# A change to a kernel

A Trainium2 kernel in Tile. Each change is traced through the code before it is run; then its result is given, and at the end why.

## The inputs

From the reference program:

~~~python
D_MODEL = 1024
BATCH = 1
SEQ = 256
DEPTH = 2
EPS = 1e-6
MLA_HEADS = 8
MLA_Q_LORA = 256
MLA_KV_LORA = 128
MLA_NOPE = 128
MLA_ROPE = 64
MLA_V = 128
MLA_QK = MLA_NOPE + MLA_ROPE
MLA_IN = MLA_Q_LORA + MLA_KV_LORA + MLA_ROPE
ROPE_THETA = 10000.0
Q_BLOCK = 128
MLSTM_HEADS = 8
MLSTM_V = D_MODEL // MLSTM_HEADS
MLSTM_QK = MLSTM_V // 2
MLSTM_QK_TOT = MLSTM_HEADS * MLSTM_QK
MLSTM_V_TOT = MLSTM_HEADS * MLSTM_V
MLSTM_IN = 2 * MLSTM_QK_TOT + MLSTM_V_TOT + D_MODEL + 2 * MLSTM_HEADS
MLSTM_CHUNK = 64
CONV_W = 4
GATE_CAP = 15.0
D_FF = 7 * D_MODEL // 2
N_EXPERTS = 8
TOP_K = 2
N_EVEN = (DEPTH + 1) // 2
N_ODD = DEPTH // 2
kernel_name = 'hybrid_mla_mlstm_moe_trunk'
~~~

The reference program's inputs, by name, type and shape:

~~~text
x: float32 [1, 256, 1024]
positions: int32 [1, 256]
norm_mix: float32 [2, 1024]
norm_ffn: float32 [2, 1024]
final_norm: float32 [1024]
mla_w_in: float32 [1, 1024, 448]
mla_q_norm: float32 [1, 256]
mla_w_qb: float32 [1, 256, 1536]
mla_kv_norm: float32 [1, 128]
mla_w_kvb: float32 [1, 128, 2048]
mla_w_out: float32 [1, 1024, 1024]
mlstm_w_in: float32 [1, 1024, 3088]
mlstm_conv_w: float32 [1, 4, 1024]
mlstm_conv_b: float32 [1, 1024]
mlstm_gate_b: float32 [1, 16]
mlstm_head_norm: float32 [1, 1024]
mlstm_w_out: float32 [1, 1024, 1024]
ffn_w_gate: float32 [1, 1024, 3584]
ffn_w_up: float32 [1, 1024, 3584]
ffn_w_down: float32 [1, 3584, 1024]
moe_router: float32 [1, 1024, 8]
moe_w_gate: float32 [1, 8, 1024, 3584]
moe_w_up: float32 [1, 8, 1024, 3584]
moe_w_down: float32 [1, 8, 3584, 1024]
~~~

## The kernel

This version passes the check below. Parts that the changes do not touch are left out, as marked.

~~~python
from contextlib import ExitStack
from functools import partial
import numpy as np
import concourse.bass as bass
import concourse.tile as tile
from concourse import mybir
from concourse.masks import make_identity
from concourse._compat import with_exitstack
F32 = mybir.dt.float32
F32R = mybir.dt.float32r
BF16 = mybir.dt.bfloat16
I32 = mybir.dt.int32
AF = mybir.ActivationFunctionType
OP = mybir.AluOpType
AX = mybir.AxisListType
P = 128
S = 256
NT = S // P
D = 1024
KB = D // P
EPS = 1e-6
HEADS = 8
Q_LORA, KV_LORA, NOPE, ROPE, VD = 256, 128, 128, 64, 128
QK = NOPE + ROPE
MLA_IN = Q_LORA + KV_LORA + ROPE
DFF = 3584
NCH = DFF // 512
NE = 8
MASKED = -1e30
SHIFT = 1000.0
TWO_PI = 6.283185307179586
NB_RAW = 9
NB_HI = 4
NB_LO = 4
AHEAD = 3
WARM1 = 8
WARM2 = 2
FIRST = 2
SECOND = 3
T_LAG = 2
START0 = 5
START1 = 1
START2 = 6
START3 = 2
START4 = 4
EARLY = (4, 0, 0), (4, 0, 1), (0, 0, 0), (0, 0, 1)
def _parts_of_two_pi():
    parts, rest = [], TWO_PI
    for bits in (8, 8, 8):
        m, e = np.frexp(rest)
        piece = float(np.ldexp(np.floor(m * 2**bits), e - bits))
        parts.append(piece)
        rest -= piece
    parts.append(float(np.float32(rest)))
    return parts
@with_exitstack
def trunk(ctx: ExitStack, tc: tile.TileContext, out, rope_inv, x, positions, norm_mix, norm_ffn,
          final_norm, mla_w_in, mla_q_norm, mla_w_qb, mla_kv_norm, mla_w_kvb, mla_w_out, mlstm_w_in,
          mlstm_conv_w, mlstm_conv_b, mlstm_gate_b, mlstm_head_norm, mlstm_w_out, ffn_w_gate,
          ffn_w_up, ffn_w_down, moe_router, moe_w_gate, moe_w_up, moe_w_down):
    nc = tc.nc
    one = ctx.enter_context(tc.tile_pool(name="one", bufs=1))
    weights = ctx.enter_context(tc.tile_pool(name="weights", bufs=1))
    big = ctx.enter_context(tc.tile_pool(name="big", bufs=1))
    work = ctx.enter_context(tc.tile_pool(name="work", bufs=2))
    psum = ctx.enter_context(tc.tile_pool(name="psum", bufs=1, space=bass.MemoryType.PSUM))
    count = [0]
    def uniq(name):
        count[0] += 1
        return f"{name}_{count[0]}"
    def const(shape, dtype, name):
        return one.tile(shape, dtype, name=name, tag=name)
    def bigt(shape, dtype, name):
        return big.tile(shape, dtype, name=uniq(name), tag="big", bufs=6)
    SHARED = {"lat": "hid", "qr": "act", "rope_u": "ye_hi", "rope_v": "ye_lo", "pr": "act", "pT": "hid",
              "conv": "hid", "qks": "act", "y": "hid",
              "pack0": "hT_hi", "pack1": "hT_lo", "pack2": "ye_hi", "pos_i": "oh", "pos_f": "oh", "ang": "ohT", "turns": "ohT",
              "rows": "hT_hi", "rb": "oh", "g_rows": "oh", "nM": "ye_hi", "gr": "ohT", "Mr": "ohT"}
    def tmp(shape, dtype, name):
        tag = SHARED.get(name, name)
        return work.tile(shape, dtype, name=uniq(name), tag=tag, bufs={"act": 3, "junk": 1}.get(tag, 2))
    def ps(tag, shape, dtype=F32):
        return psum.tile(shape, dtype, name=uniq("ps_" + tag), tag=tag, bufs=4)
    def load(src, shape, key=None):
        if key in early:
            return early.pop(key)
        n = int(np.prod(shape[1:]))
        t = weights.tile([P, 2048], F32, name=uniq("raw"), tag="raw", bufs=NB_RAW)
        v = t[:, :n]
        if len(shape) == 3:
            v = v.rearrange("p (k c) -> p k c", k=shape[1])
        nc.sync.dma_start(v, src)
        return v
    early = {}
    held = []
    def load_early(src, key):
        early[key] = bigt([P] + list(src.shape[1:]), F32, "early")
        nc.gpsimd.dma_start(early[key], src)
    class Stream:
        def __init__(self):
            self.items, self.ready, self.later, self.at = [], [], [], 0
        def piece(self, src, shape, use, after=None, key=None):
            raw = []
            def get(j):
                if not raw:
                    raw.append(load(src, shape, key))
                v = raw[0]
                return split(v[:, 2 * j:2 * j + 2] if shape[1] == 4 else v[:, j])
            self.items.append((lambda: get(0), lambda w: use(0, w), None))
            self.items.append((lambda: get(1), lambda w: use(1, w), after))
        def fill(self, upto):
            while len(self.ready) < upto and self.at + len(self.ready) < len(self.items):
                self.ready.append(self.items[self.at + len(self.ready)][0]())
        def soon(self, n, f):
            self.later.append([n, f])
        def run(self):
            while self.at < len(self.items):
                self.fill(AHEAD + 1)
                _, use, after = self.items[self.at]
                use(self.ready.pop(0))
                self.at += 1
                for entry in list(self.later):
                    entry[0] -= 1
                    if entry[0] == 0:
                        self.later.remove(entry)
                        entry[1]()
                if after:
                    after()
    def split(v, sub=nc.vector):
        shape = list(v.shape)
        n = int(np.prod(shape[1:]))
        hi = weights.tile([P, 1024], F32R, name=uniq("whi"), tag="whi", bufs=NB_HI)[:, :n]
        lo = weights.tile([P, 1024], F32R, name=uniq("wlo"), tag="wlo", bufs=NB_LO)[:, :n]
        if len(shape) == 3:
            hi = hi.rearrange("p (k c) -> p k c", k=shape[1])
            lo = lo.rearrange("p (k c) -> p k c", k=shape[1])
        with ExitStack() as order:
            if held:
                for ins in held.pop(0):
                    order.enter_context(tc.issue_after(ins))
            nc.scalar.copy(hi, v)
            if sub:
                sub.tensor_sub(lo, v, hi.bitcast(F32))
        return hi, lo
    def mm3(o, l, r, start, stop):
        nc.tensor.matmul(o, l[0], r[0], start=start, stop=False)
        nc.tensor.matmul(o, l[0], r[1], start=False, stop=False)
        nc.tensor.matmul(o, l[1], r[0], start=False, stop=stop)
    def cols(w):
        return w.rearrange("(k p) c -> p k c", p=P)
# ... lines 151 to 156 left out
    PACKS = [("pack0", [(norm_mix[0:1].rearrange("l (b p) -> (l b) p", p=P), 8)]),
             ("pack1", [(mla_q_norm.rearrange("l (b p) -> (l b) p", p=P), 2), (mla_kv_norm, 1)]),
             ("pack2", [(norm_ffn.rearrange("l (b p) -> (l b) p", p=P), 16),
                        (norm_mix[1:2].rearrange("l (b p) -> (l b) p", p=P), 8),
                        (mlstm_conv_w.rearrange("o w (b p) -> (o w b) p", p=P), 32),
                        (mlstm_conv_b.rearrange("o (b p) -> (o b) p", p=P), 8),
                        (mlstm_head_norm.rearrange("o (b p) -> (o b) p", p=P), 8)])]
    NCOL = 83
    COL_MIX0, COL_Q, COL_KV, COL_FFN, COL_MIX1, COL_CW, COL_CB, COL_HN = 0, 8, 10, 11, 27, 35, 67, 75
    packs = []
    def load_pack(i, queue):
        name, parts = PACKS[i]
        n = sum(rows for _, rows in parts)
        pack = tmp([n, P], F32, name)
        at_row = 0
        for src, rows in parts:
            queue.dma_start(pack[at_row:at_row + rows], src)
            at_row += rows
        packs.append((pack, n))
    load_pack(0, nc.scalar)
    pos_i = tmp([NT, P], I32, "pos_i")
    nc.gpsimd.dma_start(pos_i, positions.rearrange("o (b p) -> (o b) p", p=P))
    inv = const([P, ROPE // 2], F32, "inv")
    nc.scalar.dma_start(inv, rope_inv.to_broadcast([P, ROPE // 2]))
# ... lines 181 to 188 left out
    nc.sync.dma_start(raw_g, cols(mlstm_w_in[0])[:, :, 3072:3088])
    wr = const([P, KB, NE], F32, "wr")
    nc.sync.dma_start(wr, cols(moe_router[0]))
    filler = const([P, 512], BF16, "filler")
    nc.vector.memset(filler, 1.0)
    def keep_warm(n):
        p = ps("b", [P, 512])
        for _ in range(n):
            nc.tensor.matmul(p, filler[:, :P], filler, start=True, stop=True)
# ... lines 198 to 219 left out
    slots = const([P, S], F32, "slots")
    nc.gpsimd.iota(slots, pattern=[[1, S]], base=-int(SHIFT), channel_multiplier=0,
                   allow_small_or_imprecise_dtypes=True)
    earlier = const([P, NE, NE], F32, "earlier")
    nc.gpsimd.memset(earlier, 1.0)
    nc.gpsimd.affine_select(out=earlier, in_=earlier, compare_op=OP.is_gt, fill=0.0, base=0,
                            pattern=[[1, NE], [-1, NE]], channel_multiplier=0)
    R = 32 + HEADS
    gg = const([P, NT, R], F32, "gg")
# ... lines 229 to 234 left out
    def to_columns(i, c0):
        pack, n = packs[i]
        p = ps("b", [P, n])
        nc.tensor.transpose(p, pack, ident[:n, :n])
        nc.vector.tensor_copy(col[:, c0:c0 + n], p)
    def gain(i):
        return col[:, i:i + 1]
    def rsqrt_steps(ssq, scales, name):
        n = ssq.shape[1]
        v = tmp([P, n], F32, name + "_v")
        y = tmp([P, n], F32, name + "_y")
# ... lines 246 to 252 left out
        if n <= NT:
            steps.append(partial(nc.vector.tensor_scalar, v, v, -0.5, None, op0=OP.mult))
        for _ in range(3):
            if n <= NT:
# ... lines 257 to 265 left out
    def rsqrt(ssq, scales, name):
        y, steps = rsqrt_steps(ssq, scales, name)
        for step in steps:
            step()
        return y
    def square_sum(src, acc):
        junk = tmp([P, 1024], BF16, "junk")[:, :int(np.prod(src.shape[1:]))]
        nc.scalar.activation(junk, src, AF.Square, accum_out=acc)
    class Turned:
        def __init__(self, gain0):
            self.gain0, self.p = gain0, {}
        def turn(self, b, h):
            for k in range(4 * h, 4 * h + 4):
                if b == 0 and k % 2 == 0:
                    self.p[k // 2] = ps("a", [P, 2, S])
                nc.tensor.transpose(self.p[k // 2][:, k % 2, b * P:(b + 1) * P], xs[:, b, k * P:(k + 1) * P], ident)
        def parts(self, h):
            if h == 0:
                self.pair = bigt([P, KB, S], F32R, "xT_hi"), bigt([P, KB, S], F32R, "xT_lo")
            for k in (4 * h, 4 * h + 2, 4 * h + 1, 4 * h + 3):
                last = gain_split(self.pair[0][:, k:k + 1], self.pair[1][:, k:k + 1], self.p[k // 2][:, k % 2:k % 2 + 1],
                           self.gain0 + k)
            held[:] = [[(), last], [(), held[-1] if held else (), last, last]][h]
        def done(self, b, h):
            if h == 1:
                for bb in range(NT):
                    self.turn(bb, b)
                self.parts(b)
            if (b, h) == (1, 1):
                self.ssq = tmp([P, NT], F32, "turned_s")
                for bb in range(NT):
                    square_sum(xs[:, bb], self.ssq[:, bb:bb + 1])
        def rsqrt(self, name):
            return rsqrt(self.ssq, [(0, NT, D)], name)
    def gain_split(hi, lo, t, i):
        n = t.shape[1]
        for j in range(n):
            first = nc.scalar.activation(hi[:, j], t[:, j], AF.Copy, scale=gain(i + j))
            second = nc.vector.scalar_tensor_tensor(lo[:, j], t[:, j], gain(i + j), hi[:, j].bitcast(F32),
                                                    op0=OP.mult, op1=OP.subtract)
        return first.ins, second.ins
    def tok(pair, k, b):
        return pair[0][:, k, b * P:(b + 1) * P], pair[1][:, k, b * P:(b + 1) * P]
    def at(pair, *idx):
        return pair[0][idx], pair[1][idx]
    def add_to_x(p, b, h):
        nc.vector.tensor_add(xs[:, b, h * 512:(h + 1) * 512], p, xs[:, b, h * 512:(h + 1) * 512])
    def in_order():
        return tc.manual_schedule(engines={nc.tensor.engine, nc.vector.engine, nc.scalar.engine})
    class Out:
        def __init__(self, w, done=None):
            self.w, self.done = w, done
            self.acc = {(b, h): ps("b", [P, 512]) for b in range(NT) for h in range(2)}
        def rows(self, i, pair, then=None):
            raw = load(cols(self.w)[:, 2 * i:2 * i + 2], [P, 2, D])
            wps = [split(raw[:, kk]) for kk in range(2)]
# ... lines 322 to 334 left out
    def rope_steps(dst, src, cb, sb, n, on=nc.vector):
        H = ROPE // 2
        cb = cb[:, None, :].to_broadcast([P, n, H])
        sb = sb[:, None, :].to_broadcast([P, n, H])
        steps = []
        for half, cu, cv, op in ((slice(0, H), cb, sb, on.tensor_sub), (slice(H, ROPE), sb, cb, on.tensor_add)):
            u = tmp([P, HEADS, H], F32, "rope_u")[:, :n]
            v = tmp([P, HEADS, H], F32, "rope_v")[:, :n]
            steps += [partial(on.tensor_mul, u, src[:, :, :H], cu),
                      partial(on.tensor_mul, v, src[:, :, H:], cv),
                      partial(op, dst[:, :, half], u, v)]
        return steps
    def rope(*args):
        for f in rope_steps(*args):
            f()
    first = ExitStack()
    first.enter_context(in_order())
    to_columns(0, 0)
    pos_f = tmp([NT, P], F32, "pos_f")
    nc.vector.tensor_copy(pos_f, pos_i)
    posp = ps("b", [P, NT])
    pos = const([P, NT], F32, "pos")
    ssq = tmp([P, NT], F32, "mix0_s")
    x_p = [ps("a", [P, 2, S]) for _ in range(KB // 2)]
    for b in range(NT):
# ... lines 360 to 362 left out
        if b == 0:
            nc.tensor.transpose(posp, pos_f, ident[:NT, :NT])
            nc.vector.tensor_copy(pos, posp)
        keep_warm((START1, START2)[b])
    ang = tmp([P, NT, ROPE // 2], F32, "ang")
    turns = tmp([P, NT, ROPE // 2], F32, "turns")
    magic = 1.5 * 2.0**23
    sin = const([P, NT, ROPE // 2], F32, "sin")
    cos = const([P, NT, ROPE // 2], F32, "cos")
    steps = [partial(nc.vector.tensor_scalar, ang[:, b], inv, pos[:, b:b + 1], None, op0=OP.mult) for b in range(NT)]
    steps += [partial(nc.vector.tensor_scalar, turns, ang, 1.0 / TWO_PI, magic, op0=OP.mult, op1=OP.add),
             partial(nc.vector.tensor_scalar, turns, turns, magic, None, op0=OP.subtract)]
    for part in _parts_of_two_pi():
        steps.append(partial(nc.vector.scalar_tensor_tensor, ang, turns, -part, ang, op0=OP.mult, op1=OP.add))
    steps += [partial(nc.vector.tensor_scalar, ang, ang, TWO_PI / 2, -TWO_PI / 2, op0=OP.min, op1=OP.max),
              partial(nc.vector.scalar_tensor_tensor, turns, ang, -1.0, ang, op0=OP.mult, op1=OP.max)]
    rx, more = rsqrt_steps(ssq, [(0, NT, D)], "mix0")
    steps += more
    def step(n=1):
        for _ in range(min(n, len(steps))):
            steps.pop(0)()
    aT = bigt([P, KB, S], F32R, "xT_hi"), bigt([P, KB, S], F32R, "xT_lo")
    def x_block(k):
        gain_split(aT[0][:, k:k + 1], aT[1][:, k:k + 1], x_p[k // 2][:, k % 2:k % 2 + 1], COL_MIX0 + k)
        step(2)
# ... lines 388 to 390 left out
    def in_split(i, sub=nc.vector):
        w = split(raw_in[i // 2][:, 2 * (i % 2):2 * (i % 2) + 2], sub)
        step(2)
        return w
    def in_products(i, w, b):
        for l, r in ((0, 0), (1, 0), (0, 1)):
            for kk in range(2):
                k = 2 * i + kk
                nc.tensor.matmul(proj[b][:, :MLA_IN], aT[l][:, k, b * P:(b + 1) * P], w[r][:, kk],
                                 start=k + l + r == 0, stop=k == KB - 1 and r == 1)
    def q_split(k, half, sub=nc.vector):
        return split(raw_qb[k][:, half * 4 * QK:(half + 1) * 4 * QK], sub)
    QSUB = nc.gpsimd, nc.gpsimd
    w_in = [in_split(0)]
    x_block(4)
    w_in.append(in_split(1))
    for k in (6, 5, 7):
        x_block(k)
    for i in range(2, 4):
        w_in.append(in_split(i, nc.gpsimd if i == 3 else nc.vector))
    for b in range(NT):
        in_products(0, w_in[0], b)
    to_columns(1, 8)
    wq_first = [q_split(0, 0, QSUB[0])]
    step(len(steps))
    nc.scalar.activation(sin, ang, AF.Sin)
    nc.scalar.activation(cos, turns, AF.Sin, scale=-1.0, bias=half_pi)
    for b in range(NT):
        in_products(1, w_in[1], b)
    wq_first.append(q_split(1, 0, QSUB[1]))
    for b in range(NT):
        in_products(2, w_in[2], b)
# ... lines 423 to 426 left out
    def lat_squares(b):
        square_sum(proj[b][:, :Q_LORA], ssq[:, b:b + 1])
        square_sum(proj[b][:, Q_LORA:Q_LORA + KV_LORA], ssq[:, NT + b:NT + b + 1])
    lat_p = [ps("a", [P, 2, S]) for _ in range(2)]
    lats = []
    for b in range(NT):
        in_products(3, w_in[3], b)
        lat = tmp([P, 512], F32, "lat")
        lats.append(lat)
        (nc.vector.tensor_copy, nc.scalar.copy)[b](lat[:, :MLA_IN], proj[b][:, :MLA_IN])
        if b == 0:
            lat_squares(b)
    for b in range(NT):
        lat = lats[b]
        nc.vector.tensor_copy(lat[:, 448:], proj[b][:, 384:448])
        for k in range(3):
            nc.tensor.transpose(lat_p[k % 2][:, k // 2, b * P:(b + 1) * P], lat[:, k * P:(k + 1) * P], ident)
        keep_warm((START3, START4)[b])
    by_two = [P, 2, NT]
    ssq2 = ssq.rearrange("p (a b) -> p a b", b=NT)
    r, more = rsqrt_steps(ssq, [(0, NT, Q_LORA), (NT, 2 * NT, KV_LORA)], "lat")
    r2 = r.rearrange("p (a b) -> p a b", b=NT)
    steps += [partial(nc.vector.tensor_mul, ssq2, ssq2, rx2[:, None, :].to_broadcast(by_two))] + more
# ... lines 450 to 458 left out
    def lat_block(k):
        gain_split(cT_hi[:, k:k + 1], cT_lo[:, k:k + 1], lat_p[k % 2][:, k // 2:k // 2 + 1], COL_Q + k)
# ... lines 461 to 467 left out
    def q_rotary(wq4, b):
        p = ps("a", [P, 4, ROPE])
        for k in range(2):
            mm3(p, tok(cT, k, b), at(wq4[k], slice(None), slice(None), slice(NOPE, QK)), k == 0, k == 1)
        return p
    def by_head(wq):
        return [tuple(w.rearrange("p (h c) -> p h c", h=4) for w in wk) for wk in wq]
    qr_first = [q_rotary(by_head(wq_first), b) for b in range(NT)]
    rows = tmp([P, 2, S], F32, "rows")
    rows_p = ps("b", [P, 2, S])
    for a in range(2):
        for b in range(NT):
            nc.tensor.matmul(rows_p[:, a, b * P:(b + 1) * P], r[:, 2 * a + b:2 * a + b + 1].to_broadcast([P, P]), ident,
                             start=True, stop=True)
    nc.scalar.activation(rows[:, 0], rows_p[:, 0], AF.Copy, scale=scale)
    nc.scalar.copy(rows[:, 1], rows_p[:, 1])
    first.close()
    to_columns(2, 11)
    rq = rows[:, 0][:, None, :].to_broadcast([P, 2, S])
    rkv = rows[:, 1][:, None, :].to_broadcast([P, 2, S])
    rot = bigt([P, HEADS // 2 + 2, S], F32, "rot")
    qrT, krT = rot[:, :HEADS // 2], rot[:, HEADS // 2:]
    nc.gpsimd.memset(krT, 0.0)
    def rotary_key():
        kr_p = ps("b", [P, S])
        for b in range(NT):
            kr = tmp([P, 2, ROPE], F32, "kr")
            cx = tmp([P, 2, ROPE // 2], F32, "cx")
            for i, table in enumerate((cos, sin)):
                nc.vector.tensor_scalar(cx[:, i], table[:, b], rx[:, b:b + 1], None, op0=OP.mult)
            rope(kr, lats[b][:, 384:].rearrange("p (n c) -> p n c", n=2), cx[:, 0], cx[:, 1], 2)
            nc.tensor.transpose(kr_p[:, b * P:(b + 1) * P], kr, ident)
        nc.scalar.copy(krT[:ROPE, 0], kr_p[:ROPE])
        nc.scalar.copy(krT[ROPE:, 1], kr_p[ROPE:])
    vt = bigt([P, NT, D], F32, "vt")
    probs, outs = [], []
    def attend(h, pr, q, k):
        s = ps("b", [P, 3, P])
        sf = s.rearrange("p a c -> p (a c)")
# ... lines 507 to 514 left out
        for b in range(NT):
            blk = slice(b, 2 * b + 1)
            nc.vector.tensor_reduce(nm[:, b:b + 1], s[:, blk], axis=AX.XY, op=OP.max, negate=True)
            nc.scalar.activation(pr[:, blk], s[:, blk], AF.Exp, bias=nm[:, b:b + 1], accum_out=sm[:, b:b + 1])
        nc.vector.reciprocal(sm, sm)
        for b in range(NT):
            blk = slice(b, 2 * b + 1)
            nc.vector.tensor_scalar(pr[:, blk], pr[:, blk], sm[:, b:b + 1], None, op0=OP.mult)
    def heads_out(h2):
        o = ps("a", [P, 2, S])
        for j in range(2):
            h = 2 * h2 + j
            t = ps("a", [P, 3, P])
            for i in range(3):
                nc.tensor.transpose(t[:, i], probs[h][:, i], ident)
            pT = tmp([P, 3, P], F32, "pT")
            nc.vector.tensor_copy(pT, t)
            nc.tensor.matmul(o[:, j], vt[:, 0, h * VD:(h + 1) * VD], pT[:, 0:2], start=True, stop=False)
            nc.tensor.matmul(o[:, j, P:], vt[:, 1, h * VD:(h + 1) * VD], pT[:, 2], start=False, stop=True)
        hi = tmp([P, 2, S], F32R, "hT_hi")
        lo = tmp([P, 2, S], F32R, "hT_lo")
        nc.scalar.copy(hi, o)
        nc.vector.tensor_sub(lo, o, hi.bitcast(F32))
        return hi, lo
    for half in range(2):
# ... lines 540 to 545 left out
        for b in range(NT):
            p = q_rotary(wq4, b) if half else qr_first[b]
            qr = tmp([P, 4, ROPE], F32, "qr")
            rope(qr, p, cq[:, b, 0], cq[:, b, 1], 4)
            qrs.append(qr)
        for h in range(hs, hs + 4, 2):
            p = ps("a", [P, 2, S])
# ... lines 553 to 570 left out
        for b in range(NT):
# ... lines 572 to 574 left out
            nc.scalar.copy(qrT[:, 2 * half:2 * half + 2, b * P:(b + 1) * P], t)
        pr4 = bigt([P, 4, 3, P], F32, "pr")
        for h in range(hs, hs + 4):
            if half and h % 2 == 0:
                outs.append(heads_out(h // 2 - 2))
            probs.append(pr4[:, h - hs])
            attend(h, probs[h], qT[:, h - hs], kT[:, h - hs])
    x_ffn = Turned(COL_FFN)
    out_mla = Out(mla_w_out[0], x_ffn.done)
    for h2 in range(HEADS // 2):
        if h2 >= 2:
            outs.append(heads_out(h2))
        if h2:
            out_mla.rows(h2 - 1, outs[h2 - 1])
    with in_order():
        out_mla.rows(HEADS // 2 - 1, outs[-1])
    class Chunk:
        def __init__(self, aT, r, nb, wg, wu, wd, c, down, before):
            self.nb, self.wd, self.c, self.down = nb, wd, c, down
            self.hid = []
            act = []
            for which, w in enumerate((wg, wu)):
                p = [ps("a", [P, 512]) for _ in range(nb)]
                for i in range(2):
                    raw = load(cols(w)[:, 4 * i:4 * i + 4, c * 512:(c + 1) * 512], [P, 4, 512])
                    for k2 in range(2):
                        wp = split(raw[:, 2 * k2:2 * k2 + 2])
                        for b in range(nb):
                            for kk in range(2):
                                k = 4 * i + 2 * k2 + kk
                                mm3(p[b], tok(aT, k, b), at(wp, slice(None), kk), k == 0, k == KB - 1)
                for b in range(nb):
                    if which == 0:
                        a = tmp([P, 512], F32, "act")
                        nc.scalar.activation(a, p[b], AF.Silu, scale=r[:, b:b + 1])
                        act.append(a)
                    else:
                        hid = tmp([P, 512], F32, "hid")
                        nc.vector.scalar_tensor_tensor(hid, p[b], r[:, b:b + 1], act[b], op0=OP.mult, op1=OP.mult)
                        self.hid.append(hid)
                if which == 0 and before:
                    before.transposed()
        def transposed(self, tags=("hT_hi", "hT_lo")):
            self.parts = parts = []
            for b in range(self.nb):
                t = ps("a", [P, 4, P])
                for j in range(4):
                    nc.tensor.transpose(t[:, j], self.hid[b][:, j * P:(j + 1) * P], ident)
                hi = tmp([P, 4, P], F32R, tags[0])
                lo = tmp([P, 4, P], F32R, tags[1])
                nc.scalar.copy(hi, t)
                nc.vector.tensor_sub(lo, t, hi.bitcast(F32))
                parts.append((hi, lo))
        def finish(self, i):
            k = 4 * self.c + 2 * i
            raw = load(cols(self.wd)[:, k:k + 2], [P, 2, D])
            self.down(self.c, i, self.parts, [split(raw[:, kk]) for kk in range(2)])
    aT = x_ffn.pair
    r = x_ffn.rsqrt("ffn0")
    acc_ffn = {}
    x_mix = Turned(COL_MIX1)
    def dense_down(c, i, parts, wps):
        final = c == NCH - 1 and i == 1
        order = [(kk, h, b) for kk in range(2) for h in range(2) for b in range(NT)]
        if final:
            order.sort(key=lambda o: o[1:])
        for kk, h, b in order:
            first = c == 0 and i + kk == 0
            if first:
                acc_ffn[b, h] = ps("b", [P, 512])
            mm3(acc_ffn[b, h], at(parts[b], slice(None), 2 * i + kk),
                at(wps[kk], slice(None), slice(h * 512, h * 512 + 512)), first, final and kk == 1)
            if final and kk == 1:
                add_to_x(acc_ffn[b, h], b, h)
                x_mix.done(b, h)
    last = None
    for c in range(NCH):
        ch = Chunk(aT, r, NT, ffn_w_gate[0], ffn_w_up[0], ffn_w_down[0], c, dense_down, last)
        if last:
            last.finish(0)
            if c == NCH - 1:
                ch.transposed(("ye_hi", "ye_lo"))
            last.finish(1)
        last = ch
    last.finish(0)
    with in_order():
        last.finish(1)
    aT = x_mix.pair
    w1 = mlstm_w_in[0]
    wg = weights.tile([P, KB, 2, 2 * HEADS], F32R, name=uniq("whi"), tag="whi", bufs=NB_HI)
    nc.scalar.copy(wg[:, :, 0], raw_g)
    nc.vector.tensor_sub(wg[:, :, 1], raw_g, wg[:, :, 0].bitcast(F32))
    qk = bigt([P, KB, S], F32, "qk")
    def by_channel(piece):
        p2 = [ps("a", [P, 2, S]) for _ in range(2)]
        for i in range(2):
            raw = load(cols(w1)[:, 4 * i:4 * i + 4, piece * 512:(piece + 1) * 512], [P, 4, 512])
            for k2 in range(2):
                wp = split(raw[:, 2 * k2:2 * k2 + 2])
                for j in range(4):
                    for kk in range(2):
                        k = 4 * i + 2 * k2 + kk
                        mm3(p2[j // 2][:, j % 2], at(wp, slice(None), kk, slice(j * P, (j + 1) * P)),
                            at(aT, slice(None), k), k == 0 and j % 2 == 0, k == KB - 1 and j % 2 == 1)
        return p2
    def convolved(c, p):
        src = tmp([P, S], F32, "qks")
        nc.vector.tensor_mul(src, p, rb)
        cv = tmp([P, S], F32, "conv")
        nc.scalar.activation(cv, src, AF.Identity, scale=gain(COL_CW + 3 * 8 + c), bias=gain(COL_CB + c))
        on = nc.vector
        for d in range(1, 4):
            on.scalar_tensor_tensor(cv[:, d:], src[:, :S - d], gain(COL_CW + (3 - d) * 8 + c), cv[:, d:],
                                    op0=OP.mult, op1=OP.add)
        nc.scalar.activation(qk[:, c], cv, AF.Silu)
    pq = by_channel(0)
    rx = x_mix.rsqrt("mix1")
    rb_p = ps("b", [P, S])
    for b in range(NT):
        nc.tensor.matmul(rb_p[:, b * P:(b + 1) * P], rx[:, b:b + 1].to_broadcast([P, P]), ident, start=True, stop=True)
    rb = tmp([P, S], F32, "rb")
    nc.scalar.copy(rb, rb_p)
    G = 2 * HEADS
    rows_p = ps("b", [2 * G, S])
    for k in range(KB):
        for n in range(2):
            nc.tensor.matmul(rows_p, wg[:, k].rearrange("p a c -> p (a c)"), aT[n][:, k],
                             start=k + n == 0, stop=k == KB - 1 and n == 1)
    g_rows = tmp([2 * G, S], F32, "g_rows")
    nc.vector.tensor_copy(g_rows, rows_p)
    gl = const([P, NT, G], F32, "gl")
    gates_p = ps("b", [P, NT, 2, G])
    for b in range(NT):
        nc.tensor.transpose(gates_p[:, b].rearrange("p a c -> p (a c)"), g_rows[:, b * P:(b + 1) * P], ident[:2 * G, :2 * G])
    nc.vector.tensor_copy(gl, gates_p[:, :, 0])
    nc.vector.tensor_add(gl, gl, gates_p[:, :, 1])
    for b in range(NT):
        nc.vector.scalar_tensor_tensor(gl[:, b], gl[:, b], rx[:, b:b + 1], gate_b, op0=OP.mult, op1=OP.add)
    nc.scalar.activation(gl, gl, AF.Tanh, scale=1.0 / 15.0)
    nc.vector.tensor_scalar(gl, gl, 15.0, None, op0=OP.mult)
    lf = const([P, NT, HEADS], F32, "lf")
    nc.scalar.activation(lf, gl[:, :, HEADS:], AF.Exp, scale=-1.0)
    nc.scalar.activation(lf, lf, AF.Ln, bias=1.0)
    Fp = ps("b", [P, NT, HEADS])
    nc.tensor.matmul(Fp[:, 0], upto, lf[:, 0], start=True, stop=True)
    nc.tensor.matmul(Fp[:, 1], ones, lf[:, 0], start=True, stop=False)
    nc.tensor.matmul(Fp[:, 1], upto, lf[:, 1], start=False, stop=True)
# ... lines 722 to 726 left out
    for b in range(NT):
        nc.tensor.transpose(gp[:, b * P:(b + 1) * P], gg[:, b], ident)
    gr = tmp([R, S], F32, "gr")
    nc.vector.tensor_copy(gr, gp)
    Mr = tmp([R, S], F32, "Mr")
    nc.vector.tensor_tensor_scan(Mr, gr, gr, 0.0, op0=OP.max, op1=OP.max)
    nM = tmp([R, 3, P], F32R, "nM")
    for blocks, src in ((slice(0, 2), Mr), (slice(2, 3), Mr[:, P:])):
        n = src.shape[1] // P
        src = src.rearrange("p (a c) -> p a c", a=n)
        nc.vector.tensor_scalar(nM[:, blocks], src, -1.0, None, op0=OP.mult)
        nc.vector.scalar_tensor_tensor(nM[32:, blocks], src[32:], -1.0, nM[32:, blocks].bitcast(F32),
                                       op0=OP.mult, op1=OP.subtract)
    Mp = ps("b", [P, NT, HEADS])
    for b in range(NT):
        nc.tensor.transpose(Mp[:, b], Mr[:HEADS, b * P:(b + 1) * P], ident[:HEADS, :HEADS])
    floor = const([P, NT, HEADS], F32, "floor")
    nc.vector.tensor_sub(floor, nF, Mp)
# ... lines 745 to 747 left out
    def by_token(c0):
        pv = [ps("a", [P, 512]) for _ in range(NT)]
        for i in range(2):
            raw = load(cols(w1)[:, 4 * i:4 * i + 4, c0:c0 + 512], [P, 4, 512])
            for k2 in range(2):
                wp = split(raw[:, 2 * k2:2 * k2 + 2])
                for b in range(NT):
                    for kk in range(2):
                        k = 4 * i + 2 * k2 + kk
                        mm3(pv[b], tok(aT, k, b), at(wp, slice(None), kk), k == 0, k == KB - 1)
        return pv
    vx = bigt([P, NT, HEADS, VD + 1], F32, "vx")
    nc.gpsimd.memset(vx[:, :, :, VD:], 1.0)
    for piece in range(2):
        pv = by_token(1024 + piece * 512)
        if piece == 0:
            for c in range(4):
                convolved(4 + c, pq[c // 2][:, c % 2])
        else:
            nc.scalar.activation(floor, floor, AF.Exp)
        for b in range(NT):
            nc.scalar.activation(vx[:, b, 4 * piece:4 * piece + 4, :VD], pv[b].rearrange("p (h c) -> p h c", h=4),
                                 AF.Copy, scale=rx[:, b:b + 1])
    wts = [bigt([P, 4, 3, P], F32, "wts") for _ in range(2)]
    for h in range(HEADS):
        e = ps("b", [P, 3, P])
        ef = e.rearrange("p a c -> p (a c)")
        nc.tensor.matmul(ef, identb, masks.rearrange("p a c -> p (a c)"), start=True, stop=False)
        nc.tensor.matmul(ef, pick[:, h:h + 1].to_broadcast([R, P]), nM.rearrange("p a c -> p (a c)"),
                         start=False, stop=True)
        ex = tmp([P, 3, P], F32, "pr")
        nc.scalar.activation(ex[:, 0:2], e[:, 0:2], AF.Exp, bias=gg[:, 0, h:h + 1])
        nc.scalar.activation(ex[:, 2], e[:, 2], AF.Exp, bias=gg[:, 1, h:h + 1])
        s = ps("b", [P, 3, P])
        part = slice((h % 2) * 64, (h % 2) * 64 + 64)
        qh, kh = qk[part, h // 2], qk[part, 4 + h // 2]
        nc.tensor.matmul(s[:, 0:2], kh[:, :P], qh, start=True, stop=True)
        nc.tensor.matmul(s[:, 2], kh[:, P:], qh[:, P:], start=True, stop=True)
        nc.vector.scalar_tensor_tensor(wts[h // 4][:, h % 4], s, 0.125, ex, op0=OP.mult, op1=OP.mult)
    hm = []
    den = tmp([P, NT * HEADS], F32, "den")
    hsq = tmp([P, NT * HEADS], F32, "hsq")
    for h in range(HEADS):
        wt = wts[h // 4][:, h % 4]
        n = ps("b", [P, NT, VD + 1])
        nc.tensor.matmul(n[:, 0], wt[:, 0], vx[:, 0, h], start=True, stop=True)
        nc.tensor.matmul(n[:, 1], wt[:, 1], vx[:, 0, h], start=True, stop=False)
        nc.tensor.matmul(n[:, 1], wt[:, 2], vx[:, 1, h], start=False, stop=True)
        dh = den[:, 2 * h:2 * h + 2]
        nc.vector.scalar_tensor_tensor(dh, n[:, :, VD], -1.0, floor[:, :, h], op0=OP.mult, op1=OP.max)
        nc.vector.tensor_tensor(dh, n[:, :, VD], dh, op=OP.max)
        for b in range(NT):
            square_sum(n[:, b, :VD], hsq[:, 2 * h + b:2 * h + b + 1])
        hm.append(wt[:, 0:2])
        nc.vector.tensor_copy(hm[h], n[:, :, :VD])
    nc.vector.reciprocal(den, den)
    nc.vector.tensor_mul(hsq, hsq, den)
    nc.vector.tensor_mul(hsq, hsq, den)
    r = rsqrt(hsq, [(0, NT * HEADS, VD)], "head")
    nc.vector.tensor_mul(r, r, den)
    og = bigt([P, NT, D], F32, "og")
    for piece in range(2):
        pv = by_token(2048 + piece * 512)
        for b in range(NT):
            nc.scalar.activation(og[:, b, piece * 512:(piece + 1) * 512], pv[b], AF.Sigmoid, scale=rx[:, b:b + 1])
    for e, c, i in EARLY[:3]:
        load_early(cols(moe_w_down[0, e])[:, 4 * c + 2 * i:4 * c + 2 * i + 2], (e, c, i))
    xT = {}
    x_gain = bigt([P, NT, D], F32, "x_gain")
    ssq_h = const([P, 2, NT], F32, "ssq_h")
    lg = const([P, NT, NE], F32, "lg")
    lg_p = []
    gt = const([P, NT, NE, NE], F32, "gt")
    eq = const([P, NT, NE, NE], F32, "eq")
    rank = const([P, NT, NE], F32, "rank")
    sel = const([P, NT, NE], BF16, "sel")
    slot = const([P, NT, NE], F32, "slot")
    gains = []
    for h in range(2):
        gains.append(tmp([P, 512], F32, ("ye_hi", "ye_lo")[h]))
        nc.gpsimd.dma_start(gains[h], norm_ffn[1:2, h * 512:(h + 1) * 512].to_broadcast([P, 512]))
    def times_gain(b, h):
        part = slice(h * 512, (h + 1) * 512)
        nc.vector.tensor_mul(x_gain[:, b, part], xs[:, b, part], gains[h])
    def square(b, h):
        square_sum(xs[:, b, h * 512:(h + 1) * 512], ssq_h[:, h, b:b + 1])
    def transposed(b, h):
        t = ps("a", [P, 4, P])
        for j in range(4):
            nc.tensor.transpose(t[:, j], xs[:, b, (4 * h + j) * P:(4 * h + j + 1) * P], ident)
        xT[b, h] = tmp([P, 4, P], F32, "hid" if b and h else "act")
        nc.scalar.copy(xT[b, h], t)
    def logits(b, h):
        if not h:
            lg_p.append(ps("a", [P, NE]))
        for j in range(4):
            k = 4 * h + j
            nc.tensor.matmul(lg_p[b], xT[b, h][:, j], wr[:, k], start=k == 0, stop=k == KB - 1)
    def compare(b):
        full = [P, NE, NE]
        other = lg[:, b][:, None, :].to_broadcast(full)
        mine = lg[:, b][:, :, None].to_broadcast(full)
        nc.vector.tensor_copy(lg[:, b], lg_p[b])
        nc.vector.tensor_tensor(gt[:, b], other, mine, op=OP.is_gt)
        nc.vector.tensor_tensor(eq[:, b], other, mine, op=OP.is_equal)
        nc.vector.tensor_mul(eq[:, b], eq[:, b], earlier)
    def to_router(b, h):
        if h == 0:
            square(b, h)
            times_gain(b, h)
        elif b == 0:
            transposed(0, 0)
            transposed(1, 0)
            square(0, 1)
        else:
            transposed(0, 1)
            logits(0, 0)
            transposed(1, 1)
            logits(1, 0)
            logits(0, 1)
            times_gain(0, 1)
            times_gain(1, 1)
            square(1, 1)
            logits(1, 1)
    nc.vector.tensor_mul(wr, wr, col[:, COL_FFN + KB:COL_FFN + 2 * KB][:, :, None].to_broadcast([P, KB, NE]))
    out_mlstm = Out(mlstm_w_out[0], to_router)
    before = None
    for h2 in range(HEADS // 2):
        t = ps("a", [P, 2, S])
        y = tmp([P, 2, NT, VD], F32, "y")
        for j in range(2):
            h = 2 * h2 + j
            for b in range(NT):
                nc.vector.scalar_tensor_tensor(y[:, j, b], hm[h][:, b], r[:, 2 * h + b:2 * h + b + 1],
                                               og[:, b, h * VD:(h + 1) * VD], op0=OP.mult, op1=OP.mult)
                nc.tensor.transpose(t[:, j, b * P:(b + 1) * P], y[:, j, b], ident)
        hi = tmp([P, 2, S], F32R, "hT_hi")
        lo = tmp([P, 2, S], F32R, "hT_lo")
        gain_split(hi, lo, t, COL_HN + 2 * h2)
        if before:
            out_mlstm.rows(h2 - 1, before)
        before = hi, lo
    tokens, act, hid, hT, acc, frow = {}, {}, {}, {}, {}, []
    def expert_chunk(e, c):
        chunk = slice(c * 512, (c + 1) * 512)
        for w, after in ((moe_w_gate, gated), (moe_w_up, upped)):
            p = []
            for i in range(2):
                moe.piece(cols(w[0, e])[:, 4 * i:4 * i + 4, chunk], [P, 4, 512], partial(inner, e, i, p),
                          partial(after, e, c, p) if i else None)
    def inner(e, i, p, j, w):
        if i + j == 0:
            p.append(ps("a", [P, 512]))
        xg = tokens[e][0]
        for kk in range(2):
            k = 4 * i + 2 * j + kk
            mm3(p[0], (xg[:, 0, k], xg[:, 1, k]), at(w, slice(None), kk), k == 0, k == KB - 1)
    def gated(e, c, p):
        act[e, c] = tmp([P, 512], F32, "act")
        nc.scalar.activation(act[e, c], p[0], AF.Silu, scale=tokens[e][2])
        if c == 3 and e + 1 < NE:
            oh = one_hot(e + 1, 0)
            pair = bigt([P, 2, KB, P], F32R, "xg")
            for k4 in range(2):
                moe.soon(2 + 2 * k4, partial(gather, oh, pair, k4))
            moe.soon(6, lambda: tokens.update({e + 1: (pair, by_slot(oh, F32R), scales(oh))}))
        elif c == 3:
            frow.append(bigt([P, D], F32, "frow"))
            nc.gpsimd.dma_start(frow[0], final_norm[None, :].to_broadcast([P, D]))
    def upped(e, c, p):
        h = tmp([P, 512], F32, "hid")
        nc.vector.scalar_tensor_tensor(h, p[0], tokens[e][2], act.pop((e, c)), op0=OP.mult, op1=OP.mult)
        def transposed():
            t = ps("a", [P, 4, P])
            for j in range(4):
                nc.tensor.transpose(t[:, j], h[:, j * P:(j + 1) * P], ident)
            hi = tmp([P, 4, P], F32R, "hT_hi")
            lo = tmp([P, 4, P], F32R, "hT_lo")
            nc.scalar.copy(hi, t)
            nc.vector.tensor_sub(lo, t, hi.bitcast(F32))
            hT[e, c] = hi, lo
        moe.soon(T_LAG, transposed)
    def expert_down(e, c):
        for i in range(2):
            moe.piece(cols(moe_w_down[0, e])[:, 4 * c + 2 * i:4 * c + 2 * i + 2], [P, 2, D], partial(outer, e, c, i),
                      partial(summed, e) if i and c == NCH - 1 else None, (e, c, i))
    def outer(e, c, i, j, w):
        k = 2 * i + j
        for h in range(2):
            if c + k == 0:
                acc[h] = ps("b", [P, 512])
            mm3(acc[h], at(hT[e, c], slice(None), k), at(w, slice(None), slice(h * 512, h * 512 + 512)),
                c + k == 0, c == NCH - 1 and k == 3)
    def summed(e):
        ye = []
        for h in range(2):
            hi = tmp([P, 512], F32R, "ye_hi")
            nc.scalar.copy(hi, acc[h])
            ye.append([hi])
        for h in range(2):
            lo = tmp([P, 512], F32R, "ye_lo")
            nc.vector.tensor_sub(lo, acc[h], ye[h][0].bitcast(F32))
            ye[h].append(lo)
        for h in range(2):
            for b in range(NT):
                if e + 1 < NE:
                    moe.soon(1 + h, partial(scatter, e, h, b, ye[h]))
                else:
                    scatter(e, b, h, ye[b])
    def scatter(e, h, b, ye):
        ohT = tokens[e][1]
        p = ps("b", [P, 512])
        for n, part in enumerate(ye):
            nc.tensor.matmul(p, ohT[:, b * P:(b + 1) * P], part, start=n == 0, stop=n == 1)
        xo = xs[:, b, h * 512:(h + 1) * 512]
        nc.vector.scalar_tensor_tensor(xo, p, cw[:, b, e:e + 1], xo, op0=OP.mult, op1=OP.add)
    moe = Stream()
    for e in range(NE):
        for c in range(NCH):
            expert_chunk(e, c)
            if e + c:
                expert_down(*((e, c - 1) if c else (e - 1, NCH - 1)))
    expert_down(NE - 1, NCH - 1)
    for e, c, i in EARLY[3:]:
        load_early(cols(moe_w_down[0, e])[:, 4 * c + 2 * i:4 * c + 2 * i + 2], (e, c, i))
    region = ExitStack()
    region.enter_context(in_order())
    out_mlstm.rows(HEADS // 2 - 1, before, partial(moe.fill, FIRST))
    keep_warm(WARM1)
    for b in range(NT):
        compare(b)
    nc.vector.tensor_add(gt, gt, eq)
    nc.vector.tensor_reduce(rank, gt, axis=AX.X, op=OP.add)
    nc.vector.tensor_scalar(sel, rank, 2.0, None, op0=OP.is_lt)
    pp = ps("a", [P, 3, NE])
    nc.tensor.matmul(pp[:, 0], beforeb, sel[:, 0], start=True, stop=True)
    nc.tensor.matmul(pp[:, 1], onesb, sel[:, 0], start=True, stop=False)
# ... lines 985 to 988 left out
    nc.vector.scalar_tensor_tensor(slot, sel, -SHIFT, pp[:, 0:2], op0=OP.mult, op1=OP.add)
    is1 = const([P, NT, NE], F32, "is1")
    is2 = const([P, NT, NE], F32, "is2")
    top = const([P, 2, NT], F32, "top")
    tt = const([P, NT, NE], F32, "tt")
    cw = const([P, NT, NE], F32, "cw")
    most = const([P, 1], F32, "most")
    over = const([1, 1], I32, "over")
    def two_best():
        nc.vector.tensor_scalar(is2, rank, 1.0, None, op0=OP.is_equal)
        nc.vector.tensor_reduce(top[:, 0], lg, axis=AX.X, op=OP.max)
        nc.vector.tensor_mul(tt, lg, is2)
        nc.vector.tensor_reduce(most, pp[:, 2], axis=AX.X, op=OP.max)
        nc.vector.tensor_reduce(top[:, 1], tt, axis=AX.X, op=OP.add)
    def their_weights():
        nc.vector.tensor_sub(top[:, 1], top[:, 1], top[:, 0])
        nc.vector.tensor_scalar(is1, rank, 0.0, None, op0=OP.is_equal)
        nc.vector.tensor_scalar(over, most[0:1], float(P), None, op0=OP.is_gt)
        nc.vector.tensor_mul(top[:, 1], top[:, 1], r)
        nc.scalar.activation(top[:, 0], top[:, 1], AF.Sigmoid, scale=-1.0)
        nc.scalar.activation(top[:, 1], top[:, 1], AF.Sigmoid)
    def combine_weights():
        for b in range(NT):
            nc.vector.tensor_scalar(cw[:, b], is1[:, b], top[:, 0, b:b + 1], None, op0=OP.mult)
        for b in range(NT):
            nc.vector.scalar_tensor_tensor(cw[:, b], is2[:, b], top[:, 1, b:b + 1], cw[:, b], op0=OP.mult, op1=OP.add)
    def one_hot(e, base):
        oh = tmp([P, NT, P], F32, "oh")
        for b in range(NT):
            nc.vector.tensor_scalar(oh[:, b], slots[:, base:base + P], slot[:, b, e:e + 1], None, op0=OP.is_equal)
        return oh
    def by_slot(oh, dtype):
        ohT = tmp([P, S], dtype, "ohT")
        t = ps("a", [P, S])
        for b in range(NT):
            nc.tensor.transpose(t[:, b * P:(b + 1) * P], oh[:, b], ident)
        nc.scalar.copy(ohT, t)
        return ohT
    def scales(oh):
        p = ps("a", [P, 1])
        for b in range(NT):
            nc.tensor.matmul(p, oh[:, b], r[:, b:b + 1], start=b == 0, stop=b == NT - 1)
        scale = tmp([P, 1], F32, "scale")
        nc.vector.tensor_copy(scale, p)
        return scale
    def gathered(oh, k4):
        t = ps("a", [P, 4, P])
        for b in range(NT):
            for j in range(4):
                k = 4 * k4 + j
                nc.tensor.matmul(t[:, j], x_gain[:, b, k * P:(k + 1) * P], oh[:, b],
                                 start=b + j == 0, stop=b == NT - 1 and j == 3)
        return t
    def gather(oh, pair, k4):
        t = gathered(oh, k4)
        hi, lo = pair[:, 0, 4 * k4:4 * k4 + 4], pair[:, 1, 4 * k4:4 * k4 + 4]
        nc.scalar.copy(hi, t)
        nc.vector.tensor_sub(lo, t, hi.bitcast(F32))
    oh = one_hot(0, 0)
    ssq = tmp([P, NT], F32, "moe_s")
    nc.vector.tensor_add(ssq, ssq_h[:, 0], ssq_h[:, 1])
# ... lines 1050 to 1052 left out
    for k4 in range(2):
        gather(oh, pair, k4)
    tokens[0] = pair, by_slot(oh, F32R), scales(oh)
    moe.soon(1, two_best)
    moe.soon(2, their_weights)
# ... lines 1058 to 1062 left out
    with tc.If(rv > 0):
        for e in range(NE):
            oh = one_hot(e, P)
            ohT, scale = by_slot(oh, F32), scales(oh)
            for k4 in range(2):
                nc.vector.tensor_copy(xg[:, 4 * k4:4 * k4 + 4], gathered(oh, k4))
            acc = [ps("b", [P, 512]) for _ in range(2)]
            for c in range(NCH):
                gu = []
                for w in (moe_w_gate[0, e], moe_w_up[0, e]):
                    p = ps("a", [P, 512])
                    for i in range(2):
                        raw = load(cols(w)[:, 4 * i:4 * i + 4, c * 512:(c + 1) * 512], [P, 4, 512])
                        for kk in range(4):
                            nc.tensor.matmul(p, xg[:, 4 * i + kk], raw[:, kk], start=i + kk == 0, stop=i + kk == 4)
                    gu.append(p)
                a = tmp([P, 512], F32, "act")
                nc.scalar.activation(a, gu[0], AF.Silu, scale=scale)
                hid = tmp([P, 512], F32, "hid")
                nc.vector.scalar_tensor_tensor(hid, gu[1], scale, a, op0=OP.mult, op1=OP.mult)
                t = ps("a", [P, 4, P])
                for j in range(4):
                    nc.tensor.transpose(t[:, j], hid[:, j * P:(j + 1) * P], ident)
                hT = tmp([P, 4, P], F32, "hT_hi")
                nc.vector.tensor_copy(hT, t)
                for i in range(2):
# ... lines 1089 to 1094 left out
            for h in range(2):
                ye = tmp([P, 512], F32, "ye_hi")
                nc.scalar.copy(ye, acc[h])
                for b in range(NT):
                    p = ps("a", [P, 512])
                    nc.tensor.matmul(p, ohT[:, b * P:(b + 1) * P], ye, start=True, stop=True)
                    xo = xs[:, b, h * 512:(h + 1) * 512]
                    nc.vector.scalar_tensor_tensor(xo, p, cw[:, b, e:e + 1], xo, op0=OP.mult, op1=OP.add)
# ... lines 1103 to 1117 left out
_INS = ["x", "positions", "norm_mix", "norm_ffn", "final_norm", "mla_w_in", "mla_q_norm", "mla_w_qb",
# ... lines 1119 to 1121 left out
def kernel(**inputs):
# ... lines 1123 to 1128 left out
    args = {"rope_inv": nc.dram_tensor("rope_inv_dram", inv.shape, F32, kind="ExternalInput").ap()}
    for name in _INS:
        a = np.ascontiguousarray(inputs[name])
        arrays[f"{name}_dram"] = a
        args[name] = nc.dram_tensor(f"{name}_dram", a.shape, mybir.dt.from_np(a.dtype), kind="ExternalInput").ap()
    args["out"] = nc.dram_tensor("out_dram", (1, S, D), F32, kind="ExternalOutput").ap()
    with tile.TileContext(nc) as tc:
        trunk(tc, **args)
    r = run(nc, [arrays], core_ids=[0])
    return r.results[0]["out_dram"]
~~~

## The check

Each version is built for the chip and then run in the instruction-level simulator with its race detector on. The run must end, and the outputs must be finite and agree with the reference within bounds. A version can fail by a data race, a semaphore race, a deadlock, NaN or inf, wrong values, a read of memory that it has not written, or a refusal by the build. The simulator fills memory that was never written with NaN and refuses most reads of bytes that still belong to an earlier tile. Tile gives a tile its slot at its first write; tiles of one tag take their slots in the order in which the code first writes them, while other ready work may be reordered; a deadlock over slots is found when the kernel is built. The race detector takes semaphore waits and drains, with what follows from them, as order. Queue order serves between TensorE's matmuls and transposes, except in the row-tile case below; on another engine it does not order a compute instruction's write after an earlier compute instruction's read, whatever the distance. It also counts as data races, when nothing orders them, two engines on one PSUM bank and 32-partition quadrant, reads included; two matmuls from different row tiles of one tiling mode into one bank and quadrant; and two Pool instructions in which different Q7 cores both read or both write the same 16 partitions, the cores being counted from each operand's start partition. A wait on an engine's compute instruction covers its earlier compute instructions. Most reads of SBUF or PSUM bytes last written under another tensor's name are refused, padding included.

## Change 1, to the kernel above

~~~diff
--- before.py
+++ after.py
@@ -29,7 +29,8 @@
 MASKED = -1e30
 SHIFT = 1000.0
 TWO_PI = 6.283185307179586
-NB_RAW = 9
+JUNK = "hid"
+NB_RAW = 10
 NB_HI = 4
 NB_LO = 4
 AHEAD = 3
@@ -43,7 +44,7 @@
 START2 = 6
 START3 = 2
 START4 = 4
-EARLY = (4, 0, 0), (4, 0, 1), (0, 0, 0), (0, 0, 1)
+EARLY = (4, 0, 0), (4, 0, 1), (0, 1, 1), (6, 0, 0)
 def _parts_of_two_pi():
     parts, rest = [], TWO_PI
     for bits in (8, 8, 8):
@@ -72,13 +73,13 @@
         return one.tile(shape, dtype, name=name, tag=name)
     def bigt(shape, dtype, name):
         return big.tile(shape, dtype, name=uniq(name), tag="big", bufs=6)
-    SHARED = {"lat": "hid", "qr": "act", "rope_u": "ye_hi", "rope_v": "ye_lo", "pr": "act", "pT": "hid",
+    SHARED = {"lat": "hid", "qr": "act", "rope_u": "hT_hi", "rope_v": "hT_lo", "pr": "act", "pT": "hid",
               "conv": "hid", "qks": "act", "y": "hid",
-              "pack0": "hT_hi", "pack1": "hT_lo", "pack2": "ye_hi", "pos_i": "oh", "pos_f": "oh", "ang": "ohT", "turns": "ohT",
-              "rows": "hT_hi", "rb": "oh", "g_rows": "oh", "nM": "ye_hi", "gr": "ohT", "Mr": "ohT"}
+              "pack0": "hT_hi", "pack1": "hT_lo", "pack2": "hT_hi", "pos_i": "oh", "pos_f": "oh", "ang": "ohT", "turns": "ohT",
+              "junk": JUNK, "ye_hi": "hT_hi", "ye_lo": "hT_lo", "gt": "oh", "eq": "ohT", "rows": "hT_hi", "rb": "oh", "g_rows": "oh", "nM": "hT_hi", "gr": "ohT", "Mr": "ohT"}
     def tmp(shape, dtype, name):
         tag = SHARED.get(name, name)
-        return work.tile(shape, dtype, name=uniq(name), tag=tag, bufs={"act": 3, "junk": 1}.get(tag, 2))
+        return work.tile(shape, dtype, name=uniq(name), tag=tag, bufs={"act": 3, "hT_hi": 3, "hT_lo": 3}.get(tag, 2))
     def ps(tag, shape, dtype=F32):
         return psum.tile(shape, dtype, name=uniq("ps_" + tag), tag=tag, bufs=4)
     def load(src, shape, key=None):
@@ -653,7 +654,7 @@
         if last:
             last.finish(0)
             if c == NCH - 1:
-                ch.transposed(("ye_hi", "ye_lo"))
+                ch.transposed(("hT_hi", "hT_lo"))
             last.finish(1)
         last = ch
     last.finish(0)
@@ -817,14 +818,14 @@
     ssq_h = const([P, 2, NT], F32, "ssq_h")
     lg = const([P, NT, NE], F32, "lg")
     lg_p = []
-    gt = const([P, NT, NE, NE], F32, "gt")
-    eq = const([P, NT, NE, NE], F32, "eq")
+    gt = tmp([P, NT, NE, NE], F32, "gt")
+    eq = tmp([P, NT, NE, NE], F32, "eq")
     rank = const([P, NT, NE], F32, "rank")
     sel = const([P, NT, NE], BF16, "sel")
     slot = const([P, NT, NE], F32, "slot")
     gains = []
     for h in range(2):
-        gains.append(tmp([P, 512], F32, ("ye_hi", "ye_lo")[h]))
+        gains.append(tmp([P, 512], F32, ("hT_hi", "hT_lo")[h]))
         nc.gpsimd.dma_start(gains[h], norm_ffn[1:2, h * 512:(h + 1) * 512].to_broadcast([P, 512]))
     def times_gain(b, h):
         part = slice(h * 512, (h + 1) * 512)
~~~

### Trace

1. The hunks, in the diff's order.
 - Constants: new `JUNK = "hid"`; `NB_RAW` goes from 9 to 10, so tag "raw" gains one slot of 2048 × 4 = 8192 bytes per partition.
 - `EARLY`: the last two entries become `(0, 1, 1)` and `(6, 0, 0)`; this touches tag "big" (6 slots) and the keys popped in `load`.
 - `SHARED`: `rope_u`, `pack2`, `nM` and `ye_hi` go to "hT_hi"; `rope_v` and `ye_lo` to "hT_lo"; `junk` to "hid"; `gt` to "oh"; `eq` to "ohT".
 - `tmp`: "hT_hi" and "hT_lo" have 3 slots, "act" 3, every other tag 2; the one-slot "junk" tag is gone.
 - The last dense chunk's `transposed` uses the names "hT_hi" and "hT_lo".
 - `gt` and `eq` move from `const` to `tmp`; `gains` moves to the hT tags.

2. Space. Per partition: raw +8192; "ye_hi" and "ye_lo" −2 × 2 × 2048 = −8192; junk −2048; third hT slots +2 × 2048 = +4096; `gt` and `eq` −2 × 512 = −1024. The net is +1024 bytes. Several allocations lie in left-out lines, so no total can be formed. Growth is small, and this gives no fault.

3. Shapes in shared slots. `junk` is [P, 1024] BF16 = 2048 bytes, as is a [P, 512] F32 `hid`. `gt` is 2 × 8 × 8 × 4 = 512 bytes, inside an "oh" slot of 2 × 128 × 4 = 1024. `pack2` has 16 + 8 + 32 + 8 + 8 = 72 rows of 512 bytes. `nM` is 3 × 128 × 4 = 1536. All fit, since a tag is sized to its largest tile.

4. `EARLY`. Is each key popped once? `expert_down(e, c)` passes `(e, c, i)` for every e, c and i, including (0,1,1) and (6,0,0). The key shape [P, 2, D] matches and `get` takes `v[:, j]`. Does "big" run out? While expert 0 runs, the holders are `x_gain`, two tiles for expert 4, (0,1,1), (6,0,0) and xg0, six in all. xg1 is first written after `gated(0, 3)`. Is (0,1,1) consumed by then? `expert_down(0, 1)` is queued after `expert_chunk(0, 2)`, ahead of `expert_chunk(0, 3)`, so its `split` reads come earlier. xg1 then takes that slot, and xg2 takes xg0's. (6,0,0) stays until expert 6 with one rotating pair left, which is enough.

5. `junk` in "hid", at `lat_squares`. The first loop's trip b=0 writes `lat` (name "lat", tag "hid", slot 0), then runs `lat_squares(0)`: two `square_sum` calls, each a new `junk` tile. Slot 0 is held by lat0, so both use slot 1 in turn. Each junk has no reader and frees once its activation is done. Trip b=1 writes lat1 through `nc.scalar.copy`, taking slot 1. Both slots now hold lats.

6. When do the lats free? After the second loop's transposes they are still read: `rope(kr, lats[b][:, 384:]...)` in `rotary_key`, defined after `first.close()` and so necessarily called after it. lat0 and lat1 therefore remain live until those vector multiplications.

7. Is another junk written meanwhile? `if b == 0: lat_squares(b)` leaves b=1 undone in that loop, and the second loop, printed whole, has no call. Yet `rsqrt_steps(ssq, [(0, NT, Q_LORA), (NT, 2 * NT, KV_LORA)], "lat")` uses columns 1 and 3, which only trip b=1 of `lat_squares` is written to fill. Lines 423 to 426 come before its definition and before lat1. The call itself lies in left-out lines (450 to 458 or 461 to 467); its text is not shown, but its need follows from the printed lines: `r[:, 2 * a + b:2 * a + b + 1]` is read by the `rows_p` matmuls for b=1, before `first.close()`. So `lat_squares(1)` falls after lat1's first write and before those matmuls.

8. Slot count there: "hid" has 2 slots, lat0 in slot 0, lat1 in slot 1, and `lat_squares(1)` asks for a third tile. Its activation waits for lat0's release, which is the `rope` reads of `rotary_key`.

9. Can `rotary_key` be moved ahead? Its inputs `cos`, `sin`, `rx` and `lats` do not depend on `ssq`, so data alone does not forbid it. Two things do. First, the region is under `in_order()`, which names tensor, vector and scalar; the vector steps that finish `r` stand before the rope multiplications in the code. Second, the new map puts `rope_u` on "hT_hi", the tag of `rows`. Tiles of one tag are first written in code order, so `rope_u` follows `rows`. `rows` is written from `rows_p`, which needs `r`, which needs `ssq` columns 1 and 3, which need the junk activations.

10. The ring is closed: junk (b=1) waits for lat0's slot; lat0 waits for `tensor_mul(u, src...)` in `rotary_key`; that write of `u` waits for `rows`; `rows` waits for `r`; `r` waits for the accumulator of junk's activation. The third slot of "hT_hi" does not matter, since the order of first writes decides. With junk on its own tag, `lat_squares(1)` took no lat slot, so the ring is new.

11. Remaining places. In the last dense chunk, `ch.transposed(("hT_hi", "hT_lo"))` wants two tiles while two `last.parts` are live, four against three slots. The second copy waits for `last.finish(1)`, which does not read `ch.parts` and stands outside `in_order`, so it may be issued first; this does not lock by itself.

12. `square(1, 1)` in `to_router` follows `transposed(1, 1)`, which holds one "hid" slot for xT. The other slot's occupants, a `y` or an earlier junk, are finished by then. `eq` in "ohT" ends at `tensor_add(gt, gt, eq)` and `gt` at the reduce, both before `one_hot(0, 0)`. No lock there.

13. Weighing. The fault met first, on every schedule, is the slot cycle of step 10, which the build should find while giving out slots. One unprinted link is where `lat_squares(1)` is called, and step 7 bounds that. Space is a lesser risk. The forecast is a deadlock over "hid" slots.

Verdict before the run: it deadlocks (chance of passing: 5 in 100).

### Result

The version deadlocked.

~~~text
DeadlockException: Deadlock detected!
Tile junk_61_374 (needed by I-375, InstActivation from kernel.py::274) is waiting for a slot of tag 'hid' of pool 'work' (bufs=2); all of that tag's slots are held by lat_51_334, lat_54_346.
Tile ps_a_84_469 (needed by I-470, InstMatmult from kernel.py::147) is waiting for a slot of tag 'a' of pool 'psum' (bufs=4); all of that tag's slots are held by ps_a_49_326, ps_a_65_403, ps_a_66_410, ps_a_83_455.
Tile raw_240_1182 (needed by I-1183, InstDMACopy from kernel.py::93) is waiting for a slot of tag 'raw' of pool 'weights' (bufs=10); all of that tag's slots are held by raw_173_825, raw_185_880, raw_197_935, raw_202_971, raw_221_1074, raw_226_1108, raw_235_1148, raw_6_91, raw_7_93, raw_8_95.
If the tiles on a line above must be live at the same time, raise bufs= for their tag or give some of them another tag.
  line 1136, in kernel: with tile.TileContext(nc) as tc:
~~~

## Trying a fix

Steps 5 to 10 found it: junk_61_374, written by I-375, is the junk of trip b=1. lat_51_334 and lat_54_346 hold both "hid" slots. The "a" and "raw" lines likely follow. A repair must give junk a slot that no lat tile holds; "act" adds no bytes.

~~~diff
--- before.py
+++ after.py
@@ -30,5 +30,5 @@
 SHIFT = 1000.0
 TWO_PI = 6.283185307179586
-JUNK = "hid"
+JUNK = "act"
 NB_RAW = 10
 NB_HI = 4
~~~

No printed "act" tile is live at the lat squares, so the ring opens. The tightest place is `to_router`: two xT tiles and junk fill three slots, and junk frees before xT[0, 1]. Sizes match at 2048 bytes, leaving growth at 1024. The merged hT tags were never reached: summed needs hT plus two ye tiles, exactly three. Left-out uses and the space total remain risks, so a pass is likely but not sure. Chance of passing: 77 in 100.

The patched version passed the check.

The pass confirms that junk on "act" cures the fault and that the layout fits; the patched version was not run on a chip. The change is kept; junk may now wait for, or hold up, other "act" tiles. "The merged hT tags were never reached" is too wide: in the code `pack0`, on "hT_hi", is loaded and read by `to_columns(0, 0)` before the junk that waited. That the waiting tile belongs to trip b=1 leans on a left-out call. No other printed place needs mending.

## Why change 1 failed

The rule that decides is the check's: tiles of one tag are first written in code order, and when all slots of the tag are held, the next tile gets one only when an earlier tile is released. A scratch tile may therefore not need a slot whose release waits for its own result. Before the change junk had a tag of its own with one slot, so it never asked for a lat's slot.

On a chip. The build stops while the instructions are being ordered, so no program exists and nothing reaches a chip.

The trace in hindsight. The forecast reached the outcome by the real cause; steps 7 to 10 decided it, step 8 by counting two lats against two slots. Step 7 rested on a left-out call, and the message bears it out. Step 9's first reason, that `in_order()` holds back rope multiplications issued after `first.close()`, assumes unprinted builder behaviour; its second, tag order, suffices. The patched version keeps the 1024 bytes of growth, `EARLY` and step 11's four tiles against three slots, so those doubts are settled for the check. Step 12's junk on "hid" in `square(1, 1)` is not in the patched version, hence not run.

To carry over. When a scratch tile is moved onto a shared tag, count the long-lived tiles of that tag at each scratch write, and follow what releases them, first-write order of other shared tags included, back to see whether it needs the scratch instruction's result.
